# A change to a kernel

A Trainium2 kernel in Tile. Each change is traced through the code before it is run; then its result is given, and at the end why.

## The inputs

From the reference program:

~~~python
D_MODEL = 1024
BATCH = 1
SEQ = 1024
DEPTH = 1
MLSTM_HEADS = 4
MLSTM_HEAD_DIM = 256
MLSTM_WIDTH = MLSTM_HEADS * MLSTM_HEAD_DIM
MLSTM_CHUNK = 128
N_GATE_COLS = 4 * MLSTM_HEADS
LRU_WIDTH = D_MODEL
LRU_BLOCKS = 8
LRU_BLOCK_DIM = LRU_WIDTH // LRU_BLOCKS
LRU_C = 8.0
CONV_WIDTH = 4
CONV_PAD = (2, 1)
PEER_HEADS = 8
PEER_N_KEYS = 128
PEER_N_EXPERTS = PEER_N_KEYS * PEER_N_KEYS
PEER_QUERY_DIM = 256
PEER_HALF = PEER_QUERY_DIM // 2
PEER_TOPK = 16
PEER_TOKEN_BLOCK = 128
EPS = 1e-6
IN_SPLIT_SIZES = (MLSTM_WIDTH, MLSTM_WIDTH, N_GATE_COLS, LRU_WIDTH, LRU_WIDTH, 2 * D_MODEL)
D_IN = MLSTM_WIDTH * 2 + N_GATE_COLS + LRU_WIDTH * 2 + 2 * D_MODEL
kernel_name = "hybrid_mlstm_rglru_peer_encoder"
~~~

The reference program's inputs, by name, type and shape:

~~~text
x: float32 [1, 1024, 1024]
norm1_g: float32 [1, 1024]
w_in: float32 [1, 1024, 6160]
b_gates: float32 [1, 16]
mlstm_conv_w: float32 [1, 4, 1024]
mlstm_conv_b: float32 [1, 1024]
mlstm_w_q: float32 [1, 4, 256, 256]
mlstm_w_k: float32 [1, 4, 256, 256]
mlstm_w_v: float32 [1, 4, 256, 256]
mlstm_norm_g: float32 [1, 1024]
lru_conv_w: float32 [1, 4, 1024]
lru_conv_b: float32 [1, 1024]
lru_w_r: float32 [1, 2, 8, 128, 128]
lru_b_r: float32 [1, 2, 1024]
lru_w_i: float32 [1, 2, 8, 128, 128]
lru_b_i: float32 [1, 2, 1024]
lru_lambda: float32 [1, 2, 1024]
w_branch_mlstm: float32 [1, 1024, 1024]
w_branch_lru: float32 [1, 1024, 1024]
w_out: float32 [1, 1024, 1024]
norm2_g: float32 [1, 1024]
peer_w_q: float32 [1, 1024, 2048]
peer_sub_keys: float32 [1, 8, 2, 128, 128]
peer_u: float32 [1, 16384, 1024]
peer_v: float32 [1, 16384, 1024]
final_norm_g: float32 [1024]
~~~

## The kernel

This version passes the check below. Parts that the changes do not touch are left out, as marked.

~~~python
import itertools
from contextlib import ExitStack
import numpy as np
import concourse.bass as bass
import concourse.tile as tile
from concourse import mybir
F32 = mybir.dt.float32
F32R = mybir.dt.float32r
F16 = mybir.dt.float16
I32 = mybir.dt.int32
U32 = mybir.dt.uint32
AF = mybir.ActivationFunctionType
OP = mybir.AluOpType
AX = mybir.AxisListType
PSUM = bass.MemoryType.PSUM
DRAM = bass.MemoryType.DRAM
D = 1024
S = 1024
NB = 8
H = 4
HD = 256
NC = 8
EPS = 1e-6
NEG = -1.0e30
FMIN = -3.0e38
V_G1, V_MCW, V_MCB, V_MNG = 0, 8, 40, 48
V_LCW, V_LCB, V_BR, V_BI, V_LAM, V_G2, V_BG = 56, 88, 96, 112, 128, 144, 152
NV = 153
class K:
    def __init__(self, tc, A, out, dbg=None):
        self.tc, self.nc, self.A, self.out = tc, tc.nc, A, out
        self.dbg = dbg or {}
        self.uid = 0
    def name(self, p="t"):
        self.uid += 1
        return f"{p}{self.uid}"
    def u(self, dt=F32, w=None):
        t = self.pool.tile([128, w or self.pool_w], dt, name=self.name("u"), tag="u")
        return t
    def x(self, dt=F32):
        return self.pool.tile([128, 1024], dt, name=self.name("x"), tag="x", bufs=self.x_bufs)
    def ps(self):
        return self.pp.tile([128, 512], F32, name=self.name("ps"), tag="ps")
    def small(self, shape, dt=F32, tag="s", bufs=2):
        return self.sp.tile(list(shape), dt, name=self.name("s"), tag=tag, bufs=bufs)
    def const(self, shape, dt=F32):
        return self.cp.tile(list(shape), dt, name=self.name("c"))
    def mconst(self, shape, dt=F32):
        return self.sp.tile(list(shape), dt, name=self.name("c"), tag=self.name("mc"), bufs=1)
    def dram(self, shape, dt=F32):
        return self.dp.tile(list(shape), dt, name=self.name("d"))
    def sub(self, eng, out, a, b):
        (self.nc.vector if eng == "v" else self.nc.gpsimd).tensor_tensor(out, a, b, op=OP.subtract)
    def split(self, src, hi, lo, eng="v"):
        self.nc.scalar.activation(hi, src, AF.Copy)
        self.sub(eng, lo, src, hi.bitcast(F32))
    def mm3(self, out, w, m, first=True, last=True):
        (wh, wl), (mh, ml) = w, m
        mm = self.nc.tensor.matmul
        mm(out, wh, mh, start=first, stop=False)
        mm(out, wh, ml, start=False, stop=False)
        mm(out, wl, mh, start=False, stop=last)
    def ws_plan(self, items):
        self.ws_items = items
        self.ws_raw, self.ws_hl = {}, {}
        self.ws_nl = self.ws_ns = self.ws_i = 0
    def ws_load(self, upto):
        while self.ws_nl <= min(upto, len(self.ws_items) - 1):
            key, srcs, w, eng = self.ws_items[self.ws_nl]
            raw = self.wp.tile([128, 1024], F32, name=self.name("wr"), tag="raw", bufs=3)
            o = 0
            for s_ap, n in srcs:
                self.nc.sync.dma_start(raw[:, o:o + n], s_ap)
                o += n
            self.ws_raw[self.ws_nl] = raw
            self.ws_nl += 1
    def ws_split(self, upto):
        while self.ws_ns <= min(upto, len(self.ws_items) - 1):
            key, srcs, w, eng = self.ws_items[self.ws_ns]
            self.ws_load(self.ws_ns)
            raw = self.ws_raw.pop(self.ws_ns)
            hi = self.wp.tile([128, 1024], F32R, name=self.name("wh"), tag="hi", bufs=2)
            lo = self.wp.tile([128, 1024], F32R, name=self.name("wl"), tag="lo", bufs=2)
            self.split(raw[:, :w], hi[:, :w], lo[:, :w], eng)
            self.ws_hl[self.ws_ns] = (hi, lo)
            self.ws_ns += 1
    def ws_get(self, key):
        i = self.ws_i
        assert self.ws_items[i][0] == key, (self.ws_items[i][0], key)
        self.ws_i += 1
        self.ws_load(i + 2)
        self.ws_split(i + 1)
        return self.ws_hl.pop(i)
    def setup(self):
        nc = self.nc
        jp = self.mconst([128, 128], I32)
        nc.gpsimd.iota(jp, pattern=[[1, 128]], base=0, channel_multiplier=-1)
        self.ident = self.const([128, 128])
        nc.vector.tensor_scalar(self.ident, jp, 0.0, None, op0=OP.is_equal)
# ... lines 100 to 110 left out
        nc.sync.dma_start(self.pv, self.A["pvec"])
    def vec(self, base, i=0):
        return self.pv[:, base + i:base + i + 1]
    def stage_a(self):
        nc, A = self.nc, self.A
# ... lines 116 to 132 left out
        for h in range(2):
            p = self.ps()
            for i in range(4):
                dg = self.small([128, 128], tag="dgs", bufs=2)
                nc.vector.tensor_scalar(dg, self.ident, rs[:, h * 4 + i:h * 4 + i + 1], None, op0=OP.mult)
                nc.tensor.matmul(p[:, i * 128:i * 128 + 128], self.ones, dg, start=True, stop=True)
            rr.append(p)
        self.hh = [self.hp.tile([128, S], F32R, name=f"hh{d}") for d in range(NB)]
        self.hl = [self.hp.tile([128, S], F32R, name=f"hl{d}") for d in range(NB)]
# ... lines 142 to 147 left out
    def proj(self, blk):
        wh, wl = self.ws_get(("in", blk))
        p2 = [self.ps(), self.ps()]
        for h in range(2):
            c = slice(h * 512, h * 512 + 512)
            for db in range(NB):
                w = slice(db * 128, db * 128 + 128)
                self.mm3(p2[h], (wh[:, w], wl[:, w]), (self.hh[db][:, c], self.hl[db][:, c]), db == 0, db == NB - 1)
        return p2
    def lru_prep(self):
        nc = self.nc
        lam = self.pv[:, V_LAM:V_LAM + 16]
        self.sp8 = self.mconst([128, 2, 16])
        neg = self.small([128, 16], tag="q16", bufs=8)
        nc.vector.tensor_scalar(neg, lam, -1.0, None, op0=OP.mult)
        r = self.softplus(neg, [128, 16])
        nc.vector.tensor_scalar(self.sp8[:, 0], r, -8.0, None, op0=OP.mult)
        nc.vector.tensor_scalar(self.sp8[:, 1], r, 8.0, None, op0=OP.mult)
    def softplus(self, y, shape):
        nc = self.nc
        tg = "q" + str(shape[1])
        mk = lambda: self.small(shape, tag=tg, bufs=8)
        z, s, s2, p = mk(), mk(), mk(), mk()
        nc.scalar.activation(z, y, AF.Abs)
        nc.scalar.activation(z, z, AF.Exp, scale=-1.0)
        nc.vector.tensor_scalar(s, z, 2.0, None, op0=OP.add)
        nc.vector.reciprocal(s, s)
# ... lines 175 to 184 left out
    def conv(self, dst, src, wbase, bbase, blk):
        nc = self.nc
        nc.scalar.activation(dst[:, :S], src[:, 0:S], AF.Identity, scale=self.vec(wbase, blk), bias=self.vec(bbase, blk))
        for j in range(1, 4):
            nc.vector.scalar_tensor_tensor(dst[:, :S], src[:, j:j + S], self.vec(wbase, 8 * j + blk), dst[:, :S],
                                           op0=OP.mult, op1=OP.add)
    def pad_evac(self, p2):
        nc = self.nc
        x = self.u()
        nc.gpsimd.memset(x[:, 0:2], 0.0)
        nc.gpsimd.memset(x[:, S + 2:S + 3], 0.0)
        for h in range(2):
            nc.scalar.activation(x[:, 2 + h * 512:2 + h * 512 + 512], p2[h], AF.Copy)
        return x
    def lru1(self, n):
        nc = self.nc
        x = self.pad_evac(self.proj(16 + n))
        g2 = self.proj(24 + n)
        gl = self.u()
        for h in range(2):
            nc.scalar.activation(gl[:, h * 512:h * 512 + 512], g2[h], AF.Gelu)
        xc = self.u()
        self.conv(xc, x, V_LCW, V_LCB, n)
        xh, xl = self.u(F32R), self.u(F32R)
        self.split(xc[:, :S], xh[:, :S], xl[:, :S])
        self.lru_st = (gl, xc, xh, xl)
# ... lines 211 to 213 left out
        wh, wl = self.ws_get(("lru", n))
# ... lines 215 to 248 left out
    def spill(self, dst, blk, y):
        hi, lo = self.u(F32R), self.u(F32R)
        self.split(y[:, :S], hi[:, :S], lo[:, :S])
        self.nc.gpsimd.dma_start(dst[0, blk], hi[:, :S].bitcast(F32))
        self.nc.gpsimd.dma_start(dst[1, blk], lo[:, :S].bitcast(F32))
# ... lines 254 to 262 left out
        gp = p[:, :128].rearrange("p (c g) -> p c g", g=16)
# ... lines 264 to 269 left out
    def gates_b(self):
        nc = self.nc
        p = self.ps()
        for d in range(2):
            nc.tensor.matmul(p[:, d * 32:d * 32 + 32], self.tri[:, d], self.nlf[:, d * 32:d * 32 + 32], start=True, stop=True)
        self.bcum = self.mconst([128, 64])
        nc.vector.tensor_scalar(self.bcum, p[:, :64], -1.0, None, op0=OP.mult)
        self.bias = self.mconst([128, 64])
        nc.vector.tensor_tensor(self.bias, self.icol.rearrange("p d c h -> p (d c h)"), self.bcum, op=OP.subtract)
# ... lines 279 to 311 left out
    def gates_e(self):
# ... lines 313 to 317 left out
        R = self.small([64, 128], tag="R", bufs=1)
        nc.vector.tensor_scalar(R, self.cm, mc, -1.0, op0=OP.max, op1=OP.mult)
        W = self.small([64, 128], tag="W", bufs=1)
# ... lines 321 to 365 left out
        wh, wl = self.ws_get(("qk", h))
# ... lines 367 to 379 left out
        wh, wl = self.ws_get(("v", h))
# ... lines 381 to 394 left out
    def bc_rows(self, src, d, h):
        return bass.AP(tensor=src.tensor, offset=src.offset + (d * 32 + h) * 128, ap=[[0, 128], [4 * 128, NC], [1, 128]])
    def ml_core(self, h, st):
# ... lines 398 to 419 left out
        for g in range(2):
# ... lines 421 to 428 left out
            for c2 in range(2):
# ... lines 430 to 434 left out
                for i in range(2):
                    c = g * 4 + c2 * 2 + i
                    for d in range(2):
                        nc.scalar.activation(kw[d][g][:, (c % 4) * 256:(c % 4) * 256 + 256], p[:, i * 256:i * 256 + 256],
                                             AF.Copy, scale=col(self.wst, d, c))
        ht = [self.u(), self.u()]
        hv = lambda c: ht[c // 4][:, (c % 4) * 256:(c % 4) * 256 + 256]
        Cs = [None, None]
        seen = set()
        for i in range(NC):
            for d in range(2):
                c = i if d == 0 else NC - 1 - i
                t = slice(c * 128, c * 128 + 128)
                pn = self.ps()
                if i > 0:
                    for e in range(2):
                        nc.tensor.matmul(pn[:, 0:257], qs[d][e][:, t], Cs[d][:, e], start=e == 0, stop=False)
                nc.tensor.matmul(pn[:, 0:257], E[d][:, c], vv[c // 4][:, c % 4, 0:257], start=i == 0, stop=True)
                if i < NC - 1:
                    cn = self.small([128, 2, 257], tag=f"C{d}", bufs=2)
                    for e in range(2):
                        pc = self.ps()
                        nc.tensor.matmul(pc[:, 0:257], kw[d][c // 4][:, (c % 4) * 256 + e * 128:(c % 4) * 256 + e * 128 + 128],
                                         vv[c // 4][:, c % 4, 0:257], start=True, stop=True)
                        if i == 0:
                            nc.vector.tensor_copy(cn[:, e], pc[:, 0:257])
                        else:
                            nc.vector.scalar_tensor_tensor(cn[:, e], Cs[d][:, e], col(self.decay, d, c), pc[:, 0:257],
                                                           op0=OP.mult, op1=OP.add)
# ... lines 464 to 468 left out
                if c not in seen:
                    seen.add(c)
                    nc.scalar.activation(hv(c), pn[:, 0:256], AF.Copy, scale=r)
                else:
                    nc.vector.scalar_tensor_tensor(hv(c), pn[:, 0:256], r, hv(c), op0=OP.mult, op1=OP.add)
        return ht
    def ml_o(self, h):
        nc = self.nc
        so = []
        for e in range(2):
            p2 = self.proj(8 + 2 * h + e)
            t = self.u()
            for hf in range(2):
                nc.scalar.activation(t[:, hf * 512:hf * 512 + 512], p2[hf], AF.Sigmoid)
            so.append(t)
        return so
    def ml_out(self, h, ht, so):
# ... lines 486 to 497 left out
        for e in range(2):
# ... lines 499 to 505 left out
            self.spill(self.ym_d, 2 * h + e, y)
    def mg(self, blk):
        nc = self.nc
        p2 = self.proj(32 + blk)
        t = self.u()
        for hf in range(2):
            nc.scalar.activation(t[:, hf * 512:hf * 512 + 512], p2[hf], AF.Sigmoid)
        nc.gpsimd.dma_start(self.mg_d[blk], t[:, :S])
    def mixers(self):
        plan = []
        inw = lambda b: plan.append((("in", b), [(self.A["win"][b], 1024)], 1024, "v"))
        seq = []
        for n in range(NB + 1):
            if n < NB:
                seq += [("lru1", n)]
            if n == 0:
                seq += [("ga",)]
            if n > 0:
                seq += [("lru2", n - 1)]
            if 1 <= n <= 5:
                seq += [("g" + "bcdef"[n - 1],)]
            if n == NB - 1:
                seq += [("x", 0)]
        seq += [("mg", 0), ("mg", 1)]
        for h in range(H):
            seq += [("qkv", h)]
            seq += [("x", h + 1)] if h < H - 1 else [("mg", 14), ("mg", 15)]
            seq += [("core", h), ("o", h), ("mg", 2 + 3 * h), ("out", h), ("mg", 3 + 3 * h), ("mg", 4 + 3 * h)]
        for s_ in seq:
            if s_[0] == "lru1":
                inw(16 + s_[1])
                inw(24 + s_[1])
            elif s_[0] == "lru2":
                n = s_[1]
                plan.append((("lru", n), [(self.A["lwr"][n], 256), (self.A["lwi"][n], 256)], 512, "v"))
            elif s_[0] == "ga":
                inw(48)
            elif s_[0] == "x":
                inw(2 * s_[1])
                inw(2 * s_[1] + 1)
            elif s_[0] == "o":
                inw(8 + 2 * s_[1])
                inw(9 + 2 * s_[1])
            elif s_[0] == "mg":
                inw(32 + s_[1])
            elif s_[0] == "qkv":
# ... lines 552 to 556 left out
        st = {}
        for s_ in seq:
            o = s_[0]
            if o == "lru1":
                self.lru1(s_[1])
                st["l", s_[1]] = self.lru_st
            elif o == "lru2":
                self.lru2(s_[1], st.pop(("l", s_[1])))
            elif o[0] == "g" and len(o) == 2:
                getattr(self, "gates_" + o[1])()
            elif o == "x":
                st["x", s_[1]] = self.ml_x(s_[1])
            elif o == "qkv":
                self.ml_qkv(s_[1], st["x", s_[1]])
            elif o == "core":
                st["h", s_[1]] = self.ml_core(s_[1], st.pop(("x", s_[1])))
            elif o == "o":
                st["o", s_[1]] = self.ml_o(s_[1])
            elif o == "out":
                self.ml_out(s_[1], st.pop(("h", s_[1])), st.pop(("o", s_[1])))
            elif o == "mg":
                self.mg(s_[1])
    def merge_items(self, g):
        A = self.A
        e = lambda i: "v" if i % 3 else "p"
        it = []
        for nm, n in (("bm", 8), ("bl", 8), ("wo", 8), ("wq", 16)):
            it += [((nm, g, i), [(A[nm][i], 1024)], 1024, e(i)) for i in range(n)]
        return it
    def load_hl(self, src, t0, T):
        r = []
        for i in range(4):
            pr = []
            for hl in range(2):
                t = self.u(F32R)
                self.nc.sync.dma_start(t[:, :2 * T].bitcast(F32).rearrange("p (c t) -> p c t", t=T),
                                       src[hl, 2 * i:2 * i + 2, :, t0:t0 + T].rearrange("c p t -> p c t"))
                pr.append(t)
            r.append(pr)
        return lambda cb, hl: r[cb // 2][hl][:, (cb % 2) * T:(cb % 2) * T + T]
    def merge(self, g, b0, nb):
        nc = self.nc
        T, t0 = nb * 128, b0 * 128
        pair = lambda lst, d: lst[d // 2][:, (d % 2) * T:(d % 2) * T + T]
        y = self.load_hl(self.ym_d, t0, T)
        mt = []
        for d in range(NB):
# ... lines 604 to 606 left out
            nc.sync.dma_start(gt[:, :T], self.mg_d[d, :, t0:t0 + T])
            wh, wl = self.ws_get(("bm", g, d))
            p = self.ps()[:, :T]
            for cb in range(NB):
                w = slice(cb * 128, cb * 128 + 128)
                self.mm3(p, (wh[:, w], wl[:, w]), (y(cb, 0), y(cb, 1)), cb == 0, cb == NB - 1)
            nc.vector.tensor_tensor(pair(mt, d), p, gt[:, :T], op=OP.mult)
            yield
        y = self.load_hl(self.yl_d, t0, T)
        mh, ml = [], []
        for d in range(NB):
# ... lines 618 to 621 left out
            nc.sync.dma_start(gt[:, :T], self.mg_d[8 + d, :, t0:t0 + T])
            wh, wl = self.ws_get(("bl", g, d))
            p = self.ps()[:, :T]
            for cb in range(NB):
                w = slice(cb * 128, cb * 128 + 128)
                self.mm3(p, (wh[:, w], wl[:, w]), (y(cb, 0), y(cb, 1)), cb == 0, cb == NB - 1)
            nc.vector.tensor_tensor(gt[:, :T], p, gt[:, :T], op=OP.mult)
            nc.vector.tensor_tensor(pair(mt, d), pair(mt, d), gt[:, :T], op=OP.add)
            self.split(pair(mt, d), pair(mh, d), pair(ml, d))
            yield
        x1, pss, pend = [], self.ps()[:, :T], None
        for d in range(NB):
# ... lines 634 to 636 left out
            nc.sync.dma_start(xt[:, :T], self.A["xT"][d, :, t0:t0 + T])
            wh, wl = self.ws_get(("wo", g, d))
            p = self.ps()[:, :T]
            for cb in range(NB):
                w = slice(cb * 128, cb * 128 + 128)
                self.mm3(p, (wh[:, w], wl[:, w]), (pair(mh, cb), pair(ml, cb)), cb == 0, cb == NB - 1)
            if pend is not None:
                nc.tensor.matmul(pss, self.ones, pend, start=d == 1, stop=False)
            nc.vector.tensor_tensor(pair(x1, d), p, xt[:, :T], op=OP.add)
            nc.scalar.activation(xt[:, :T], pair(x1, d), AF.Square)
            pend = xt[:, :T]
            yield
        for b in range(nb):
            xn = self.u()
            for hf in range(2):
                p = self.ps()
                for i in range(4):
                    nc.tensor.transpose(p[:, i * 128:i * 128 + 128], pair(x1, hf * 4 + i)[:, b * 128:b * 128 + 128], self.ident)
                nc.scalar.activation(xn[:, hf * 512:hf * 512 + 512], p, AF.Copy)
            nc.sync.dma_start(self.x1_d[b0 + b], xn[:, :D])
        nc.tensor.matmul(pss, self.ones, pend, start=False, stop=True)
        rr = self.u()[:, :T]
        nc.vector.tensor_scalar(rr, pss, 1.0 / D, EPS, op0=OP.mult, op1=OP.add)
# ... lines 660 to 662 left out
        for d in range(4):
            hh.append(self.u(F32R))
            hl.append(self.u(F32R))
        qh = lambda d: (pair(hh, d), pair(hl, d))
        for d in range(NB):
            t = pair(x1, d)
            nc.vector.scalar_tensor_tensor(t, t, self.vec(V_G2, d), rr, op0=OP.mult, op1=OP.mult)
            self.split(t, *qh(d))
            if d % 2 and b0 < self.ND:
                n = min(nb, self.ND - b0) * 128
                for i, hx in enumerate((hh, hl)):
                    nc.sync.dma_start(self.h2t_d[i, d - 1:d + 1, :, t0:t0 + n].rearrange("c p t -> p c t"),
                                      hx[d // 2][:, :2 * T].bitcast(F32).rearrange("p (c t) -> p c t", t=T)[:, :, :n])
        yield
        qt = []
        for c in range(16):
            if c % 2 == 0:
                qt.append(self.u())
            wh, wl = self.ws_get(("wq", g, c))
            p = self.ps()[:, :T]
            for d in range(NB):
                w = slice(d * 128, d * 128 + 128)
                self.mm3(p, (wh[:, w], wl[:, w]), qh(d), d == 0, d == NB - 1)
            nc.scalar.activation(pair(qt, c), p, AF.Copy)
            if c == 3:
                for b in range(max(0, self.ND - b0), nb):
                    hn = self.u()
                    for hf in range(2):
                        p = self.ps()
                        for i in range(4):
                            nc.tensor.transpose(p[:, i * 128:i * 128 + 128], pair(x1, hf * 4 + i)[:, b * 128:b * 128 + 128], self.ident)
                        nc.scalar.activation(hn[:, hf * 512:hf * 512 + 512], p, AF.Copy)
                    nc.sync.dma_start(self.h2_d[b0 + b], hn[:, :D])
            if c % 4 == 3:
                qd = c // 4
                key = self.u()
                nc.sync.dma_start(key[:, :512], self.A["keys"][qd])
                for b in range(nb):
                    p = self.ps()
                    for i in range(4):
                        nc.tensor.matmul(p[:, i * 128:i * 128 + 128], pair(qt, qd * 4 + i)[:, b * 128:b * 128 + 128],
                                         key[:, i * 128:i * 128 + 128], start=True, stop=True)
                    sc = self.u()
                    nc.scalar.activation(sc[:, :512], p, AF.Copy)
                    nc.sync.dma_start(self.sc_d[b0 + b, :, qd], sc[:, :512])
            yield
    STAIR = [(0, 1, 16, 0), (1, 1, 8, 16), (2, 1, 5, 24), (3, 1, 4, 29), (4, 1, 3, 33), (5, 3, 2, 36), (8, 8, 1, 42)]
    NCAND = 50
    def stair(self, eng, out, src):
        for a, na, nb, o in self.STAIR:
            x = src[:, :, 0, a:a + na]
            y = src[:, :, 1, 0:nb]
            z = out[:, :, o:o + na * nb]
            if na > 1 and nb > 1:
                x = x[:, :, :, None].to_broadcast([128, 8, na, nb])
                y = y[:, :, None, :].to_broadcast([128, 8, na, nb])
                z = z.rearrange("p h (a b) -> p h a b", b=nb)
            elif na == 1:
                x = x.to_broadcast([128, 8, nb])
            else:
                y = y.to_broadcast([128, 8, na])
            eng.tensor_tensor(z, x, y, op=OP.add)
    def top16(self, vals, v, ix, n):
        nc = self.nc
        r = self.small([128, 128], tag="rep", bufs=3)[:, :n]
        nc.vector.max(v[:, 0:8], vals)
        nc.vector.match_replace(r, v[:, 0:8], vals, FMIN)
        nc.vector.max(v[:, 8:16], r)
        nc.vector.max_index(ix[:, 0:8], v[:, 0:8], vals)
        nc.vector.max_index(ix[:, 8:16], v[:, 8:16], r)
    def topk(self, b, res):
        nc = self.nc
        sc = []
        for i in range(2):
            t = self.x()
            nc.sync.dma_start(t.rearrange("p (q n) -> p q n", n=512), self.sc_d[b, :, 2 * i:2 * i + 2])
            sc.append(t)
        v = self.small([128, 8, 2, 16], tag="tv", bufs=1)
        ix = self.small([128, 8, 2, 16], U32, tag="ti", bufs=1)
        for hp in range(16):
            self.top16(sc[hp // 8][:, (hp % 8) * 128:(hp % 8) * 128 + 128], v[:, hp // 2, hp % 2], ix[:, hp // 2, hp % 2], 128)
            yield
        ixf = self.small([128, 8, 2, 16], tag="tif", bufs=1)
        nc.vector.tensor_copy(ixf, ix)
        nc.vector.tensor_scalar(ixf[:, :, 0], ixf[:, :, 0], 128.0, None, op0=OP.mult)
        cand = self.small([128, 8, self.NCAND], tag="cand", bufs=1)
        ci = self.small([128, 8, self.NCAND], tag="ci", bufs=1)
        self.stair(nc.vector, cand, v)
        self.stair(nc.gpsimd, ci, ixf)
        yield
        bv = self.small([128, 8, 16], tag="bv", bufs=1)
        bp = self.small([128, 8, 16], U32, tag="bp", bufs=1)
        for h in range(8):
            self.top16(cand[:, h], bv[:, h], bp[:, h], self.NCAND)
            if h % 2:
                yield
        ph = self.small([128, 8, 16], F16, tag="ph", bufs=1)
        nc.vector.tensor_copy(ph, bp)
        gate = self.small([128, 8, 16], tag="gate", bufs=2)
        nc.vector.tensor_tensor(gate, bv, bv[:, :, 0:1].to_broadcast([128, 8, 16]), op=OP.subtract)
        nc.scalar.activation(gate, gate, AF.Exp)
        ssum = self.small([128, 8], tag="ssum", bufs=2)
        nc.vector.tensor_reduce(ssum, gate, axis=AX.X, op=OP.add)
        nc.vector.reciprocal(ssum, ssum)
        nc.vector.tensor_tensor(gate, gate, ssum[:, :, None].to_broadcast([128, 8, 16]), op=OP.mult)
        yield
        idf = self.small([128, 8, 16], tag="idf", bufs=2)
        n = self.NCAND
        pr = [None] * 8
        for h in range(9):
            if h < 8:
                oh = self.small([128, n, 16], F16, tag="oh", bufs=2)
                nc.vector.tensor_tensor(oh, self.iota_p, ph[:, h:h + 1].to_broadcast([128, n, 16]), op=OP.is_equal)
                pr[h] = self.x()[:, :n * 16].rearrange("p (a k) -> p a k", k=16)
                nc.gpsimd.tensor_tensor(pr[h], oh, ci[:, h][:, :, None].to_broadcast([128, n, 16]), op=OP.mult)
            if h > 0:
                nc.vector.tensor_reduce(idf[:, h - 1], pr[h - 1].rearrange("p a k -> p k a"), axis=AX.X, op=OP.add)
                pr[h - 1] = None
            if h % 2:
                yield
        res["id"], res["gate"] = idf.rearrange("p h k -> p (h k)"), gate.rearrange("p h k -> p (h k)")
    def gsmall(self, shape, dt=F32, tag="s", bufs=2):
        return self.gp.tile(list(shape), dt, name=self.name("g"), tag=tag, bufs=bufs)
    def gmat(self, b, res):
        nc = self.nc
        idi = self.gsmall([128, 128], I32, tag="idi", bufs=1)
        nc.vector.tensor_copy(idi, res["id"])
        ij = self.gsmall([128, 2, 128], I32, tag="ij", bufs=1)
        nc.vector.tensor_single_scalar(ij[:, 0], idi, 7, op=OP.logical_shift_right)
        nc.vector.tensor_single_scalar(ij[:, 1], idi, 127, op=OP.bitwise_and)
        ijf = self.gsmall([128, 2, 128], tag="ijf", bufs=1)
        nc.vector.tensor_copy(ijf, ij)
        yield
        p = self.ps()
        nc.tensor.transpose(p[:, 0:128], ijf[:, 0], self.ident)
        nc.tensor.transpose(p[:, 128:256], ijf[:, 1], self.ident)
        nc.tensor.transpose(p[:, 256:384], res["gate"], self.ident)
        ijh = self.gsmall([128, 2, 128], F16, tag="ijh", bufs=2)
        nc.vector.tensor_copy(ijh, p[:, 0:256].rearrange("p (a t) -> p a t", t=128))
        gh = self.gsmall([128, 2, 128], F16, tag="gh", bufs=2)
        nc.scalar.activation(gh[:, 0], p[:, 256:384], AF.Copy, scale=32768.0)
        nc.vector.scalar_tensor_tensor(gh[:, 1], p[:, 256:384], 32768.0, gh[:, 0], op0=OP.mult, op1=OP.subtract)
        yield
        TS, TG = 4, self.TG
        bc = lambda x, t: x[:, None, t:t + TS].to_broadcast([128, 128, TS])
        prev = None
        for s_ in range(128 // TS + 1):
            if s_ < 128 // TS:
                t = s_ * TS
                oi, oj, ghi, glo = (self.gsmall([128, 128, TS], F16, tag="oh%d" % i, bufs=2) for i in range(4))
                nc.vector.tensor_tensor(oi, self.iota_n, bc(ijh[:, 0], t), op=OP.is_equal)
                nc.vector.tensor_tensor(oj, self.iota_n, bc(ijh[:, 1], t), op=OP.is_equal)
                nc.vector.tensor_tensor(ghi, oj, bc(gh[:, 0], t), op=OP.mult)
                (nc.gpsimd if s_ % 2 else nc.vector).tensor_tensor(glo, oj, bc(gh[:, 1], t), op=OP.mult)
                cur = (t, oi, ghi, glo)
            else:
                cur = None
            if prev is not None:
                t, oi, ghi, glo = prev
                if t % TG == 0:
                    stg = self.gp.tile([128, 32, TG, 4], F32, name=self.name("stg"), tag="stg", bufs=2)
                for q in range(TS // 4):
                    p = self.ps()
                    for k in range(4):
                        i = q * 4 + k
                        o = p[:, k * 128:k * 128 + 128]
                        nc.tensor.matmul(o, oi[:, :, i], ghi[:, :, i], start=True, stop=False)
                        nc.tensor.matmul(o, oi[:, :, i], glo[:, :, i], start=False, stop=True)
                    tt = t % TG + q * 4
                    nc.scalar.activation(stg[:, :, tt:tt + 4, :].rearrange("p g t j -> p t g j"),
                                         p.rearrange("p (t g j) -> p t g j", t=4, j=4), AF.Copy, scale=1.0 / 32768.0)
                if (t + TS) % TG == 0:
                    tb = b * 128 + t + TS - TG
                    nc.sync.dma_start(self.g_d[:, :, tb:tb + TG, :].rearrange("g i t j -> i g t j"), stg)
            prev = cur
            yield
    def side_dense(self, blocks):
        for b in blocks:
            res = {}
            yield from self.topk(b, res)
            yield from self.gmat(b, res)
    def dload(self, nm, j):
        if j > 127:
            return
        t = self.wp.tile([128, 1024], F32, name=self.name("wr"), tag="raw", bufs=3)
        self.nc.sync.dma_start(t, self.A[nm][j])
        if nm == "u5" and j % 4 == 0:
            self.gt[j // 4] = self.gp.tile([128, self.TD, 4], F32, name=self.name("gt"), tag="gt", bufs=2)
            self.nc.sync.dma_start(self.gt[j // 4], self.g_d[j // 4])
        self.dw[nm, j] = t
    def dsplit(self, nm, j):
        if j > 127:
            return
        t = self.dw[nm, j]
        if nm == "u5":
            h = self.wp.tile([128, 1024], F32R, name=self.name("wh"), tag="hi", bufs=2)
            l = self.wp.tile([128, 1024], F32R, name=self.name("wl"), tag="lo", bufs=2)
        else:
            h = self.d2.tile([128, 1024], F32R, name=self.name("vh"), tag="vh", bufs=2)
            l = self.d2.tile([128, 1024], F32R, name=self.name("vl"), tag="vl", bufs=2)
        self.split(t, h, l, "p" if nm == "u5" else "v")
        self.dw[nm, j] = (h, l)
    def dense(self):
        nc = self.nc
        TD, ND, N = self.TD, self.ND, self.TD // 2
        self.dw, self.gt = {}, {}
        outs = [(t, hf) for t in range(ND) for hf in range(2)]
        perm = {o: self.ps() for o in outs[:self.NPERM]}
        Y = [self.u() if any((t, hf) not in perm for hf in range(2)) else None for t in range(ND)]
        wt = {}
        def vout(o, j, w, v):
            t, hf = o
            c = slice(hf * 512, hf * 512 + 512)
            tt = slice(t * 128, t * 128 + 128)
            pm = o in perm
            p = perm[o] if pm else self.ps()
            self.mm3(p, (w[0][:, tt], w[1][:, tt]), (v[0][:, c], v[1][:, c]), not pm or j == 0, not pm or j == 127)
            if not pm:
                y = Y[t][:, c]
                if j == 0:
                    nc.vector.tensor_copy(y, p)
                else:
                    nc.vector.tensor_tensor(y, p, y, op=OP.add)
        self.dload("u5", 0)
        self.dsplit("u5", 0)
        vo = outs[self.NPERM:] + outs[:self.NPERM]
        for j in range(129):
            if j < 128:
                self.dload("u5", j + 1)
                self.dload("v5", j)
                self.dsplit("u5", j + 1)
                uh, ul = self.dw.pop(("u5", j))
                gel = self.d2.tile([128, TD], F32, name=self.name("gel"), tag="gel", bufs=2)
                wh = self.d2.tile([128, TD], F32R, name=self.name("wdh"), tag="wh", bufs=2)
                wl = self.d2.tile([128, TD], F32R, name=self.name("wdl"), tag="wl", bufs=2)
                for hf in range(2):
                    c = slice(hf * N, hf * N + N)
                    p = self.ps()[:, :N]
                    for db in range(NB):
                        w = slice(db * 128, db * 128 + 128)
                        self.mm3(p, (uh[:, w], ul[:, w]), (self.h2h[db][:, c], self.h2l[db][:, c]), db == 0, db == NB - 1)
                    nc.scalar.activation(gel[:, c], p, AF.Gelu)
                    nc.gpsimd.tensor_tensor(gel[:, c], gel[:, c], self.gt[j // 4][:, c, j % 4], op=OP.mult)
                    yield
            if j > 0:
                w, v = wt.pop(j - 1), self.dw.pop(("v5", j - 1))
            for n_, o in enumerate(vo):
                if j > 0:
                    vout(o, j - 1, w, v)
                if j < 128 and n_ == 4:
                    self.split(gel, wh, wl, "v")
                    wt[j] = (wh, wl)
                if j < 128 and n_ == len(vo) - 2:
                    self.dsplit("v5", j)
                yield
        self.perm, self.Y = perm, Y
    def finish(self, b, x):
        nc = self.nc
        ss = self.small([128, 1], tag="fss", bufs=2)
        j = self.u()
        nc.scalar.activation(j[:, :D], x, AF.Square, accum_out=ss)
        nc.vector.tensor_scalar(ss, ss, 1.0 / D, EPS, op0=OP.mult, op1=OP.add)
        nc.vector.reciprocal(ss, ss)
        nc.scalar.activation(ss, ss, AF.Sqrt)
        nc.vector.scalar_tensor_tensor(x, x, ss, self.fg[:, :D], op0=OP.mult, op1=OP.mult)
        nc.sync.dma_start(self.out[b * 128:b * 128 + 128, :], x)
    def dense_out(self):
        nc = self.nc
        for t in range(self.ND):
            x = self.u()
            nc.sync.dma_start(x[:, :D], self.x1_d[t])
            for hf in range(2):
                c = slice(hf * 512, hf * 512 + 512)
                y = self.perm.get((t, hf))
                if y is None:
                    y = self.Y[t][:, c]
                nc.vector.tensor_tensor(x[:, c], y, x[:, c], op=OP.add)
            self.finish(t, x[:, :D])
    def gather(self, blocks):
        nc = self.nc
        KB = 8
        for b in blocks:
            res = {}
            yield from self.topk(b, res)
            idi = self.small([128, 128], I32, tag="idg", bufs=2)
            nc.vector.tensor_copy(idi, res["id"])
# ... lines 949 to 952 left out
            nc.sync.dma_start(acc[:, :D], self.x1_d[b])
            junk = self.small([128, D], F16, tag="gjunk", bufs=1)
            rows = {}
            def fetch(k, which):
                t = self.x()
                nc.gpsimd.indirect_dma_start(out=t[:, :D], out_offset=None, in_=self.A["pu" if which == "u" else "pv"],
                                             in_offset=bass.IndirectOffsetOnAxis(ap=idi[:, k:k + 1], axis=0))
                rows[which, k] = t
# ... lines 961 to 967 left out
            LA = self.LA
# ... lines 969 to 971 left out
            for n, (which, k) in enumerate(order):
                if n + LA < len(order):
                    fetch(order[n + LA][1], order[n + LA][0])
                c = k // KB
                r = rows.pop((which, k))
                if which == "u":
# ... lines 978 to 981 left out
                    if k % KB == KB - 1:
                        w = self.small([128, KB], tag="wgt", bufs=2)
                        nc.scalar.activation(w, dots[c], AF.Gelu)
                        nc.vector.tensor_tensor(w, w, gate[:, c * KB:c * KB + KB], op=OP.mult)
                        ws[c] = w
                else:
                    nc.vector.scalar_tensor_tensor(acc[:, :D], r[:, :D], ws[c][:, k % KB:k % KB + 1], acc[:, :D],
                                                   op0=OP.mult, op1=OP.add)
                yield
            self.finish(b, acc[:, :D])
            yield
    def late_consts(self):
        nc = self.nc
        A = self.A
        n = self.NCAND
        self.iota_p = self.cp2.tile([128, n, 16], F16, name="iota_p")
        nc.gpsimd.iota(self.iota_p, pattern=[[1, n], [0, 16]], base=0, channel_multiplier=0, allow_small_or_imprecise_dtypes=True)
        self.iota_n = self.gp.tile([128, 128, 4], F16, name="iota_n")
        nc.gpsimd.iota(self.iota_n, pattern=[[1, 128], [0, 4]], base=0, channel_multiplier=0, allow_small_or_imprecise_dtypes=True)
def body(tc, A, out, dbg=None, ND=6):
    nc = tc.nc
    kk = K(tc, A, out, dbg)
    kk.ND, kk.TD, kk.TG, kk.NPERM, kk.LA = ND, ND * 128, 16, 4, 4
    with ExitStack() as es:
        mk = lambda **a: es.enter_context(tc.tile_pool(**a))
        al = lambda **a: tc.alloc_tile_pool(reuse_waits="tile", **a)
        kk.cp = mk(name="cp", bufs=1)
        kk.wp = mk(name="wp", bufs=2)
        kk.pp = mk(name="pp", bufs=8, space=PSUM)
        kk.dp = mk(name="dp", bufs=1, space=DRAM)
        kk.hp = al(name="hp", bufs=1)
        kk.sp = al(name="sp1", bufs=2, side="right")
        kk.pool = al(name="m1", bufs=22, side="right")
        kk.pool_w = 1032
        kk.yl_d, kk.ym_d = kk.dram([2, NB, 128, S]), kk.dram([2, NB, 128, S])
        kk.mg_d = kk.dram([16, 128, S])
        kk.x1_d, kk.h2_d = kk.dram([8, 128, D]), kk.dram([8, 128, D])
        kk.sc_d = kk.dram([8, 128, 4, 512])
        kk.g_d = kk.dram([32, 128, kk.TD, 4])
        kk.h2t_d = kk.dram([2, NB, 128, kk.TD])
        kk.setup()
        kk.stage_a()
        kk.lru_prep()
        kk.mixers()
        kk.pool.release()
        kk.sp.release()
        kk.hp.release()
        kk.cp2 = al(name="cp2", bufs=1)
        kk.sp = al(name="sp2", bufs=2, side="right")
        kk.gp = al(name="gp2", bufs=2, side="right")
        kk.late_consts()
        kk.pool = al(name="m2", bufs=M2_BUFS, side="right")
        kk.pool_w, kk.x_bufs = 1024, 5
        groups = GROUPS
        kk.ws_plan([it for g in range(len(groups)) for it in kk.merge_items(g)])
        kk.ws_load(1)
        main = itertools.chain(*(kk.merge(g, b0, nb) for g, (b0, nb) in enumerate(groups[1:], 1)))
        for _ in kk.merge(0, *groups[0]):
            pass
        side = kk.side_dense(range(ND))
        for _ in main:
            for _ in range(SIDE):
                next(side, None)
        for _ in side:
            pass
        kk.pool.release()
        kk.gp.release()
        kk.cp3 = al(name="cp3", bufs=1)
        kk.h2h, kk.h2l = ([kk.cp3.tile([128, kk.TD], F32R, name=f"h2{x}{d}") for d in range(NB)] for x in "hl")
        for i, hx in enumerate((kk.h2h, kk.h2l)):
            for d in range(NB):
                nc.sync.dma_start(hx[d].bitcast(F32), kk.h2t_d[i, d])
        kk.gp = al(name="gp3", bufs=2, side="right")
        kk.d2 = al(name="d2", bufs=2, side="right")
        kk.pool = al(name="m3", bufs=M3_BUFS, side="right")
        kk.x_bufs = 5
        kk.fg = kk.u()
        nc.sync.dma_start(kk.fg[:, :D], bass.AP(tensor=A["fg"].tensor, offset=A["fg"].offset, ap=[[0, 128], [1, D]]))
        for _ in kk.dense():
            pass
        for _ in kk.gather(range(ND, 8)):
            pass
        kk.dense_out()
        kk.pool.release()
        kk.d2.release()
        kk.gp.release()
        kk.sp.release()
        kk.cp3.release()
        kk.cp2.release()
M2_BUFS = 25
M3_BUFS = 8
GROUPS = [(0, 4), (4, 4)]
SIDE = 5
def host(**i):
    f = lambda a: np.ascontiguousarray(a)
    a = {k: np.asarray(v) for k, v in i.items()}
    x = a["x"][0]
    d = {}
    d["xT"] = f(x.T.reshape(8, 128, S))
    w = a["w_in"][0]
    blk = lambda m: f(m.reshape(m.shape[0] // 128, 128, m.shape[1] // 128, 128).transpose(2, 1, 0, 3).reshape(
        m.shape[1] // 128, 128, m.shape[0]))
    d["win"] = blk(np.concatenate([w[:, :2048], w[:, 2064:], w[:, 2048:2064], np.zeros((D, 112), np.float32)], axis=1))
    hw = lambda m: f(m[0].reshape(H, 2, 128, 256).transpose(0, 2, 1, 3).reshape(H, 128, 512))
    d["mwq"], d["mwk"], d["mwv"] = hw(a["mlstm_w_q"]), hw(a["mlstm_w_k"]), hw(a["mlstm_w_v"])
    lw = lambda m: f(m[0].transpose(1, 2, 0, 3).reshape(8, 128, 256))
    d["lwr"], d["lwi"] = lw(a["lru_w_r"]), lw(a["lru_w_i"])
    col = lambda v: v.reshape(-1, 128).T
    d["pvec"] = f(np.concatenate([
        col(a["norm1_g"][0]), col(a["mlstm_conv_w"][0]), col(a["mlstm_conv_b"][0]), col(a["mlstm_norm_g"][0]),
        col(a["lru_conv_w"][0]), col(a["lru_conv_b"][0]), col(a["lru_b_r"][0]), col(a["lru_b_i"][0]),
        col(a["lru_lambda"][0]), col(a["norm2_g"][0]),
        np.concatenate([a["b_gates"][0], np.zeros(112, np.float32)])[:, None]], axis=1))
    d["bm"], d["bl"], d["wo"], d["wq"] = (blk(a[n][0]) for n in ("w_branch_mlstm", "w_branch_lru", "w_out", "peer_w_q"))
    d["keys"] = f(a["peer_sub_keys"][0].reshape(4, 4, 128, 128).transpose(0, 3, 1, 2).reshape(4, 128, 512))
    d["pu"], d["pv"] = f(a["peer_u"][0]), f(a["peer_v"][0])
    d["u5"] = f(a["peer_u"][0].reshape(128, 128, 8, 128).transpose(1, 3, 2, 0).reshape(128, 128, 1024))
    d["v5"] = f(a["peer_v"][0].reshape(128, 128, 1024).transpose(1, 0, 2))
    d["fg"] = f(a["final_norm_g"])
    return d
def kernel(**inputs):
    import concourse.bacc as bacc
    from concourse.bass_utils import run_bass_kernel_spmd
    arrays = {"in_" + k: v for k, v in host(**inputs).items()}
    nc = bacc.Bacc("TRN2", target_bir_lowering=False, num_devices=1)
    A = {k[3:]: nc.dram_tensor(k, v.shape, mybir.dt.from_np(v.dtype), kind="ExternalInput").ap() for k, v in arrays.items()}
    out = nc.dram_tensor("out_y", (S, D), F32, kind="ExternalOutput").ap()
    with tile.TileContext(nc) as tc:
        body(tc, A, out)
    r = run_bass_kernel_spmd(nc, [arrays], core_ids=[0])
    return r.results[0]["out_y"].reshape(1, S, D)
~~~

## The check

Each version is built for the chip and then run in the instruction-level simulator with its race detector on. The run must end, and the outputs must be finite and agree with the reference within bounds. A version can fail by a data race, a semaphore race, a deadlock, NaN or inf, wrong values, a read of memory that it has not written, or a refusal by the build. The simulator fills memory that was never written with NaN and refuses most reads of bytes that still belong to an earlier tile. Tile gives a tile its slot at its first write; tiles of one tag take their slots in the order in which the code first writes them, while other ready work may be reordered; a deadlock over slots is found when the kernel is built. The race detector takes semaphore waits and drains, with what follows from them, as order. Queue order serves between TensorE's matmuls and transposes, except in the row-tile case below; on another engine it does not order a compute instruction's write after an earlier compute instruction's read, whatever the distance. It also counts as data races, when nothing orders them, two engines on one PSUM bank and 32-partition quadrant, reads included; two matmuls from different row tiles of one tiling mode into one bank and quadrant; and two Pool instructions in which different Q7 cores both read or both write the same 16 partitions, the cores being counted from each operand's start partition. A wait on an engine's compute instruction covers its earlier compute instructions. Most reads of SBUF or PSUM bytes last written under another tensor's name are refused, padding included.

## Change 1, to the kernel above

~~~diff
--- before.py
+++ after.py
@@ -79,8 +79,8 @@
             key, srcs, w, eng = self.ws_items[self.ws_ns]
             self.ws_load(self.ws_ns)
             raw = self.ws_raw.pop(self.ws_ns)
-            hi = self.wp.tile([128, 1024], F32R, name=self.name("wh"), tag="hi", bufs=2)
-            lo = self.wp.tile([128, 1024], F32R, name=self.name("wl"), tag="lo", bufs=2)
+            hi = self.wp.tile([128, 1024], F32R, name=self.name("wh"), tag="hi", bufs=self.wb)
+            lo = self.wp.tile([128, 1024], F32R, name=self.name("wl"), tag="lo", bufs=self.wb)
             self.split(raw[:, :w], hi[:, :w], lo[:, :w], eng)
             self.ws_hl[self.ws_ns] = (hi, lo)
             self.ws_ns += 1
@@ -526,11 +526,14 @@
                 seq += [("g" + "bcdef"[n - 1],)]
             if n == NB - 1:
                 seq += [("x", 0)]
-        seq += [("mg", 0), ("mg", 1)]
+        mg = iter(range(16))
+        m = lambda n: [("mg", next(mg)) for _ in range(n)]
+        seq += m(MG[0])
         for h in range(H):
             seq += [("qkv", h)]
-            seq += [("x", h + 1)] if h < H - 1 else [("mg", 14), ("mg", 15)]
-            seq += [("core", h), ("o", h), ("mg", 2 + 3 * h), ("out", h), ("mg", 3 + 3 * h), ("mg", 4 + 3 * h)]
+            seq += [("x", h + 1)] if h < H - 1 else m(MG[1])
+            seq += [("core", h), ("o", h)] + m(MG[2]) + [("out", h)] + m(MG[3])
+        seq += [("mg", i) for i in mg]
         for s_ in seq:
             if s_[0] == "lru1":
                 inw(16 + s_[1])
@@ -578,7 +581,7 @@
                 self.mg(s_[1])
     def merge_items(self, g):
         A = self.A
-        e = lambda i: "v" if i % 3 else "p"
+        e = lambda i: "v" if g == 0 else "p"
         it = []
         for nm, n in (("bm", 8), ("bl", 8), ("wo", 8), ("wq", 16)):
             it += [((nm, g, i), [(A[nm][i], 1024)], 1024, e(i)) for i in range(n)]
@@ -705,6 +708,8 @@
                     sc = self.u()
                     nc.scalar.activation(sc[:, :512], p, AF.Copy)
                     nc.sync.dma_start(self.sc_d[b0 + b, :, qd], sc[:, :512])
+                if qd == 3:
+                    self.scored = b0 + nb
             yield
     STAIR = [(0, 1, 16, 0), (1, 1, 8, 16), (2, 1, 5, 24), (3, 1, 4, 29), (4, 1, 3, 33), (5, 3, 2, 36), (8, 8, 1, 42)]
     NCAND = 50
@@ -802,8 +807,10 @@
         gh = self.gsmall([128, 2, 128], F16, tag="gh", bufs=2)
         nc.scalar.activation(gh[:, 0], p[:, 256:384], AF.Copy, scale=32768.0)
         nc.vector.scalar_tensor_tensor(gh[:, 1], p[:, 256:384], 32768.0, gh[:, 0], op0=OP.mult, op1=OP.subtract)
+        gf = self.gsmall([128, 2, 128], tag="gf", bufs=2)
+        nc.vector.tensor_copy(gf, gh)
         yield
-        TS, TG = 4, self.TG
+        TS, TG = 8, self.TG
         bc = lambda x, t: x[:, None, t:t + TS].to_broadcast([128, 128, TS])
         prev = None
         for s_ in range(128 // TS + 1):
@@ -812,8 +819,16 @@
                 oi, oj, ghi, glo = (self.gsmall([128, 128, TS], F16, tag="oh%d" % i, bufs=2) for i in range(4))
                 nc.vector.tensor_tensor(oi, self.iota_n, bc(ijh[:, 0], t), op=OP.is_equal)
                 nc.vector.tensor_tensor(oj, self.iota_n, bc(ijh[:, 1], t), op=OP.is_equal)
-                nc.vector.tensor_tensor(ghi, oj, bc(gh[:, 0], t), op=OP.mult)
-                (nc.gpsimd if s_ % 2 else nc.vector).tensor_tensor(glo, oj, bc(gh[:, 1], t), op=OP.mult)
+                if s_ % 2:
+                    nc.vector.tensor_tensor(ghi, oj, bc(gh[:, 0], t), op=OP.mult)
+                else:
+                    for i in range(TS):
+                        nc.scalar.activation(ghi[:, :, i], oj[:, :, i], AF.Copy, scale=gf[:, 0, t + i:t + i + 1])
+                if s_ % 4 < 3:
+                    nc.gpsimd.tensor_tensor(glo, oj, bc(gh[:, 1], t), op=OP.mult)
+                else:
+                    for i in range(TS):
+                        nc.scalar.activation(glo[:, :, i], oj[:, :, i], AF.Copy, scale=gf[:, 1, t + i:t + i + 1])
                 cur = (t, oi, ghi, glo)
             else:
                 cur = None
@@ -839,6 +854,8 @@
     def side_dense(self, blocks):
         for b in blocks:
             res = {}
+            while b >= self.scored:
+                yield
             yield from self.topk(b, res)
             yield from self.gmat(b, res)
     def dload(self, nm, j):
@@ -855,8 +872,8 @@
             return
         t = self.dw[nm, j]
         if nm == "u5":
-            h = self.wp.tile([128, 1024], F32R, name=self.name("wh"), tag="hi", bufs=2)
-            l = self.wp.tile([128, 1024], F32R, name=self.name("wl"), tag="lo", bufs=2)
+            h = self.wp.tile([128, 1024], F32R, name=self.name("wh"), tag="hi", bufs=self.wb)
+            l = self.wp.tile([128, 1024], F32R, name=self.name("wl"), tag="lo", bufs=self.wb)
         else:
             h = self.d2.tile([128, 1024], F32R, name=self.name("vh"), tag="vh", bufs=2)
             l = self.d2.tile([128, 1024], F32R, name=self.name("vl"), tag="vl", bufs=2)
@@ -885,7 +902,9 @@
                     nc.vector.tensor_tensor(y, p, y, op=OP.add)
         self.dload("u5", 0)
         self.dsplit("u5", 0)
-        vo = outs[self.NPERM:] + outs[:self.NPERM]
+        np_, pm_ = outs[self.NPERM:], outs[:self.NPERM]
+        r = len(np_) // len(pm_)
+        vo = [o for i in range(len(pm_)) for o in np_[i * r:i * r + r] + pm_[i:i + 1]]
         for j in range(129):
             if j < 128:
                 self.dload("u5", j + 1)
@@ -994,24 +1013,25 @@
         nc = self.nc
         A = self.A
         n = self.NCAND
-        self.iota_p = self.cp2.tile([128, n, 16], F16, name="iota_p")
+        self.iota_p = self.cp.tile([128, n, 16], F16, name="iota_p")
         nc.gpsimd.iota(self.iota_p, pattern=[[1, n], [0, 16]], base=0, channel_multiplier=0, allow_small_or_imprecise_dtypes=True)
-        self.iota_n = self.gp.tile([128, 128, 4], F16, name="iota_n")
-        nc.gpsimd.iota(self.iota_n, pattern=[[1, 128], [0, 4]], base=0, channel_multiplier=0, allow_small_or_imprecise_dtypes=True)
+        self.iota_n = self.gp.tile([128, 128, 8], F16, name="iota_n")
+        nc.gpsimd.iota(self.iota_n, pattern=[[1, 128], [0, 8]], base=0, channel_multiplier=0, allow_small_or_imprecise_dtypes=True)
 def body(tc, A, out, dbg=None, ND=6):
     nc = tc.nc
     kk = K(tc, A, out, dbg)
     kk.ND, kk.TD, kk.TG, kk.NPERM, kk.LA = ND, ND * 128, 16, 4, 4
+    kk.wb = WB
     with ExitStack() as es:
         mk = lambda **a: es.enter_context(tc.tile_pool(**a))
         al = lambda **a: tc.alloc_tile_pool(reuse_waits="tile", **a)
         kk.cp = mk(name="cp", bufs=1)
-        kk.wp = mk(name="wp", bufs=2)
+        kk.wp = al(name="wp", bufs=2)
         kk.pp = mk(name="pp", bufs=8, space=PSUM)
         kk.dp = mk(name="dp", bufs=1, space=DRAM)
         kk.hp = al(name="hp", bufs=1)
         kk.sp = al(name="sp1", bufs=2, side="right")
-        kk.pool = al(name="m1", bufs=22, side="right")
+        kk.pool = al(name="m1", bufs=M1_BUFS, side="right")
         kk.pool_w = 1032
         kk.yl_d, kk.ym_d = kk.dram([2, NB, 128, S]), kk.dram([2, NB, 128, S])
         kk.mg_d = kk.dram([16, 128, S])
@@ -1026,7 +1046,6 @@
         kk.pool.release()
         kk.sp.release()
         kk.hp.release()
-        kk.cp2 = al(name="cp2", bufs=1)
         kk.sp = al(name="sp2", bufs=2, side="right")
         kk.gp = al(name="gp2", bufs=2, side="right")
         kk.late_consts()
@@ -1046,6 +1065,9 @@
             pass
         kk.pool.release()
         kk.gp.release()
+        kk.wp.release()
+        kk.wp = al(name="wp2", bufs=2)
+        kk.wb = 2
         kk.cp3 = al(name="cp3", bufs=1)
         kk.h2h, kk.h2l = ([kk.cp3.tile([128, kk.TD], F32R, name=f"h2{x}{d}") for d in range(NB)] for x in "hl")
         for i, hx in enumerate((kk.h2h, kk.h2l)):
@@ -1067,11 +1089,14 @@
         kk.gp.release()
         kk.sp.release()
         kk.cp3.release()
-        kk.cp2.release()
-M2_BUFS = 25
+        kk.wp.release()
+M2_BUFS = 22
 M3_BUFS = 8
 GROUPS = [(0, 4), (4, 4)]
-SIDE = 5
+SIDE = 3
+MG = (2, 2, 2, 0)
+M1_BUFS = 20
+WB = 3
 def host(**i):
     f = lambda a: np.ascontiguousarray(a)
     a = {k: np.asarray(v) for k, v in i.items()}
~~~

### Trace

1. Hunks in order.
 - `ws_split`, `dsplit`: tags "hi"/"lo" take `bufs=self.wb`.
 - `mixers`: "mg" order comes from an iterator and `MG`.
 - `merge_items`: "v" for group 0, else "p".
 - `merge`: sets `self.scored`; `side_dense` yields until `b < self.scored`.
 - `gmat`: new tile `gf`, `TS` 8, products over DVE, ACT and Pool.
 - `dense`: `vo` interleaved.
 - `late_consts`: `iota_p` in `cp`, `iota_n` [128,128,8].
 - `body`: `wb`, `wp` through `al`, `cp2` gone, `wp` released and `wp2` opened; M1 20, M2 22, SIDE 3, WB 3.

2. Names. `kk.wb = WB` runs at the head of `body`, before any `ws_split`. `MG`, `M1_BUFS` and `WB` are module globals read only at call time. `self.scored` is first read by `next(side)`, after `merge(0)` was exhausted; its c = 15 trip has qd = 3 and sets 0+4 = 4. The test sits inside the `c % 4 == 3` block, where `qd` is bound. No unbound name remains.

3. Could the guard spin for ever? Blocks 0..3 pass at once. Block 4 yields while scored is 4. `main` runs group 1 to its end, where c = 15 sets 4+4 = 8; only then does `for _ in side` drain. So the loop ends, and `topk(4)` is emitted after `sc_d[4]` is written. Pacing: group 1 yields 8+8+8+1+16 = 41 times, 123 side steps; with the guard, no step count is relied on.

4. `mixers`: m(2) gives mg 0,1; heads 0..2 take 2,3 / 4,5 / 6,7; head 3 takes 8,9 through `MG[1]` and 10,11 through `MG[2]`; the tail takes 12..15. All sixteen occur once. The plan and the execution walk the same `seq`, so the `ws_get` assertion holds. Every `mg_d` block is emitted before `merge` reads it.

5. Weight ring with three slots. `ws_get(i)` loads to i+2 and splits to i+1, so two hi/lo pairs are needed at once and the third is slack. At the end of merge, all items have been popped. `wb = 2` follows together with `wp2`, so `dsplit` runs with two: u5 j and j+1. That covers j = 0, 64 and 127, and `dsplit` returns at j+1 = 128.

6. Pool order. The left SBUF stack is cp, wp, hp; hp is released first, and with `cp2` gone nothing lies on wp when `kk.wp.release()` comes. `sp2` remains on the right. Then wp2 and cp3 open on the left and close as cp3, wp2; cp closes with the ExitStack. `iota_p` must outlive phase 2, since `gather` calls `topk`; cp lasts to the end. wp2 opens with `reuse_waits="tile"`, and its raw, hi and lo tiles are written over all 1024 columns before reading.

7. Space in phase 2, bytes per partition. cp: 512+512+640+1600 = 3264 (`ones` taken as one 128-column tile). wp: 9×4096 = 36864. m2: (22+5)×4096 = 110592. gp2: idi 512, ij 1024, ijf 1024, ijh 1024, gh 1024, gf 2048, four oh tags 16384, stg 16384, iota_n 2048, together 41472. sp2: rep 1536, tv/ti/tif 3072, cand and ci 3200, bv and bp 1024, ph 256, gate 1024, ssum 64, idf 1024, oh 3200, fss 64, idg 1024, gjunk 2048, wgt 64, dots about 64: 17664. Sum 209856 against 212992, the trn2 room that the Trainium skill's SBUF page gives (224 KiB less 16 KiB). About 3 KiB remains for left-out constants of `setup` and `gather`; those lines cannot be checked.

8. Phase 3: 3264 + 28672 + cp3 49152 + d2 34816 + gp3 24576 + m3 53248 + sp2 17664 = 211392. The 1600 bytes of `iota_p` merely moved from cp2, so this total is unchanged. Phase 1: wp +8192, cp +1600, m1 −2×4128 = −8256; net +1536. sp1 is partly hidden, so no total can be formed; the growth is small.

9. Slot deadlock in m2 with 22 "u" slots (side code uses "x" and gp tiles, not "u"). Branch 1: y 8 + mt 4 + gt 1 = 13. Branch 2 at d = 6: y 8, mt[3], mh 4, ml 4, gt = 18, taking mh/ml as one tile per pair. wo: mh 4, ml 4, x1 4, xt and pend 2 = 14. wq near c = 3: x1 4, hh 4, hl 4, qt 2, key, sc or hn = 16. Each is below 22, and earlier tiles' last accesses come first in code order.

10. m1 with 20 slots. `ml_core` shows kw 4 and ht 2; qs is indexed by d and e (4), E by d (2), vv by halves (2). Without the tiles that `ml_x` of the next head keeps, this is 14. Allocations in `ml_x`, `ml_qkv`, `ml_out` and `lru2` are left out, so 20 cannot be proved enough. Nothing printed exceeds it.

11. `gmat` indices. t = 0, 8, ..., 120; `bc` gives [128,128,8], matching `iota_n` and the oh tiles. For t = 0: stg is made, q = 0,1 write tt 0 and 4. t = 8: tt 8 and 12, then (8+8)%16 = 0 and tb = b·128+0. t = 120: tt 8, 12, tb = b·128+112. The trip s_ = 16 only consumes prev. Two buffers per oh tag hold cur and prev. i reaches 7, inside TS.

12. `gf` is a DVE copy of both halves of `gh`, emitted after both are written; it is fp32 [128,2,128]. `gf[:, 0, t+i:t+i+1]` is a [128,1] pointer scale in SBUF. The Trainium skill's ScalarE page says ACTIVATE accepts per-partition scales, and bf16 or fp32 operands do not alter the function; `ml_core` already uses `AF.Copy` with such a scale. oj is 0 or 1, so the product is exactly `gh` again in F16. All 8 slices are written for even s_ (ghi) and for s_%4 = 3 (glo), the rest in whole by DVE or Pool. Every matmul operand therefore has its bytes.

13. Do ACT, DVE and Pool collide here? All these operands are SBUF, and tile dependencies supply the waits from oj to ghi/glo, to the matmuls, and back to slot reuse. The Pool instructions all start at partition 0, so the cores keep their own 16 partitions. p is read by DVE and ACT as before, under Tile's bank serialization.

14. `dense`: 12 outputs, np_ 8, pm_ 4, r = 2, so `vo` is np,np,pm four times: each output once. Permanent tiles now take banks during j = 1 among rotating ones; four banks remain for the others, each freed by its DVE or ACT read in code order. Permanent groups sit in their own banks, so no other `start` clears them. Split at n_ = 4 and `dsplit` at n_ = 10 still precede `wt.pop` and `dw.pop` of the next j.

15. Group 1 weights take `sub` on Pool from SBUF raw and hi: no PSUM operand, and group 0 had already used that path for some items.

16. Weighing. No race, missing write or wrong index appears. The riskiest new access is the ACT product reading `gf`, closed by `nc.vector.tensor_copy(gf, gh)` before the yield. Residual doubt lies in 20 slots of m1 and the tight space, each partly behind unseen lines. A pass is expected.

Verdict before the run: it passes the check (chance of passing: 83 in 100).

### Result

The version passed the check.

## Why change 1 passed

A near version produced NaN or inf:

~~~text
NonfiniteError: d6_80 has 65536 nan elements, 50%
~~~

From that version to this one:

~~~diff
--- before.py
+++ after.py
@@ -709,4 +709,6 @@
                     nc.scalar.activation(sc[:, :512], p, AF.Copy)
                     nc.sync.dma_start(self.sc_d[b0 + b, :, qd], sc[:, :512])
+                if qd == 3:
+                    self.scored = b0 + nb
             yield
     STAIR = [(0, 1, 16, 0), (1, 1, 8, 16), (2, 1, 5, 24), (3, 1, 4, 29), (4, 1, 3, 33), (5, 3, 2, 36), (8, 8, 1, 42)]
@@ -853,4 +855,6 @@
         for b in blocks:
             res = {}
+            while b >= self.scored:
+                yield
             yield from self.topk(b, res)
             yield from self.gmat(b, res)
@@ -1090,5 +1094,5 @@
 M3_BUFS = 8
 GROUPS = [(0, 4), (4, 4)]
-SIDE = 5
+SIDE = 3
 MG = (2, 2, 2, 0)
 M1_BUFS = 20
~~~

The easiest break is the pacing of `topk` against group 1 of `merge`, because `sc_d` for blocks 4 and 5 is written there. `TS, TG = 8, self.TG` shortens a side block: `topk` yields 26 times, and `gmat` now 2+17 = 19 instead of 2+33 = 35. A block takes 45 side steps, not 61.

Group 1 yields 41 times. In the near version `SIDE = 5` gives 205 side steps, and four blocks use 180. Side step 181 thus starts `topk(4)` right after main's 37th yield, which is c = 11. `sc_d[4]` then has qd 0 to 2 but not qd 3. The second load, `2 * i:2 * i + 2` with i = 1, has one written half and one unwritten half. That matches 65536 NaN elements, 128×512, 50%; `sc_d` is the sixth `dram` tile, so d6. A tile read before its write in code order gets no dependency on that write, so Tile cannot repair this.

Here `SIDE = 3` gives only 123 steps, so block 4 starts after `main` has ended. `while b >= self.scored` would hold it at any SIDE. Either alone suffices by this count (each alone: not run). The kernel before the change was protected by 4×61 = 244 steps against 205.

On a chip. No chip run of this version is shown, and a pass in the simulator leaves that open.

The trace in hindsight. Step 3 decided it: it closes the order of the `sc_d` write and read by the guard and counts 41 yields and 123 side steps correctly. One statement there is false: "Block 4 yields while scored is 4". Four blocks take 180 steps, so by the end of `main` the side work is only in block 2, and block 4 meets `scored` = 8; the guard never waits in this version. The step did not count 45 steps per block, and so missed that the shorter `gmat` made the guard necessary at `SIDE = 5`. Step 16 named `gf` as riskiest instead of this read. Steps 7, 8 and 10 rested on left-out lines; the pass settles that space and the 20 slots of m1 suffice.

To carry over. When a change shortens one of two interleaved generators, as the larger `TS` did here, recount the yields of both and check that each DRAM tile's writes are still emitted before its reads.
